# A change to a kernel

A Trainium2 kernel in Tile. Each change is traced through the code before it is run; then its result is given, and at the end why.

## The inputs

From the reference program:

~~~python
D_MODEL = 1024
BATCH = 1
SEQ = 256
DEPTH = 1
CTX_LEN = 256
GRID_W = 64
HEAD_DIM = 64
GQA_HEADS = 8
GQA_KV_HEADS = 2
GQA_GROUP = GQA_HEADS // GQA_KV_HEADS
DIFF_HEADS = 4
DIFF_V_DIM = 2 * HEAD_DIM
MIX_WIDTH = GQA_HEADS * HEAD_DIM + DIFF_HEADS * DIFF_V_DIM
A_Q_COLS = GQA_HEADS * HEAD_DIM
A_KV_COLS = GQA_KV_HEADS * HEAD_DIM
B_QK_COLS = DIFF_HEADS * 2 * HEAD_DIM
B_V_COLS = DIFF_HEADS * DIFF_V_DIM
QKV_COLS = A_Q_COLS + 2 * A_KV_COLS + 2 * B_QK_COLS + B_V_COLS
Q_BLOCK = 128
ROPE_THETA = 10000.0
N_EXPERTS = 32
TOP_K = 4
D_FF = D_MODEL
SWIGLU_ALPHA = 1.702
SWIGLU_LIMIT = 7.0
EXPERT_BLOCK = 128
N_MOD = 6
EPS = 1e-6
DEPTH_2 = 2
N_MIXERS = 2
N_RET = (DEPTH_2 + 1) // 2
N_S5 = DEPTH_2 // 2
RET_HEADS = 4
RET_DK = D_MODEL // RET_HEADS
RET_DV = 2 * RET_DK
RET_QK = RET_HEADS * RET_DK
RET_V = RET_HEADS * RET_DV
RET_PROJ = 2 * RET_QK + 2 * RET_V
RET_CHUNK = 128
ROPE_BASE = 10000.0
S5_GROUP = 16
S5_GROUPS = D_MODEL // S5_GROUP
S5_STATE = 64
def setup_inputs(seed=0):
    out = dict(first_inputs(seed))
    for name, value in second_inputs(seed + 1).items():
        if name != "x":
            out[name + "_2"] = value
    return out
def setup_inputs(seed=0):
    import zlib
    import numpy as np
    out = dict(_drawn_inputs(seed))
    spreads = {}
    factors = {'g_attn': 3.538,
     'gqa_q_norm': 8.0,
     'gqa_k_norm': 8.0,
     'b_router': 3.978,
     'b_in': 8.0,
     'b_out': 8.0,
     's5_lam_re_2': 64.0,
     's5_log_dt_2': 16.211,
     's5_b_re_2': 25.743,
     's5_b_im_2': 24.979,
     's5_c_re_2': 23.706,
     's5_c_im_2': 28.024,
     'ffn_conv_b_2': 5.172,
     'final_norm_g_2': 7.944,
     'diff_subln': 3.825,
     's5_lam_im_2': 5.839}
    for name, (base, spread) in spreads.items():
        noise = np.random.default_rng([zlib.crc32(name.encode()), seed]).standard_normal(out[name].shape)
        drawn = base * np.exp(spread * noise) if base else spread * noise
        out[name] = __import__('jax').numpy.asarray(drawn.astype(out[name].dtype))
    for name, factor in factors.items():
        out[name] = (out[name] * factor).astype(out[name].dtype)
    return out
~~~

## The kernel

This version passes the check below. Parts that the changes do not touch are left out, as marked.

~~~python
from contextlib import ExitStack
import concourse.bass as bass
import concourse.tile as tile
from concourse import mybir
from concourse._compat import with_exitstack
from concourse.masks import make_identity
F32 = mybir.dt.float32
F32R = mybir.dt.float32r
I32 = mybir.dt.int32
U32 = mybir.dt.uint32
ACTF = mybir.ActivationFunctionType
ALU = mybir.AluOpType
AX = mybir.AxisListType
PSUM = bass.MemoryType.PSUM
EPS = 1e-6
NSTAGE = 4
NADA = 2
NMORE = 3
AHEAD = 3
LOW = 500
# ... lines 21 to 28 left out
def bc(ap, dim, n):
    a = list(ap.ap)
    a.insert(dim, [0, n])
    return bass.AP(tensor=ap.tensor, offset=ap.offset, ap=a)
class Ctx:
    pass
class Stream:
    def __init__(self, nc, pool, n, width):
        self.nc, self.pool, self.n, self.width = nc, pool, n, width
        self.sources, self.tiles, self.more = [], {}, None
        self.issued = self.at = 0
        self.held = {}
    def add(self, srcs):
        self.sources += srcs
    def extend(self, pool, n, last):
        self.more = (pool, n, self.issued, last)
    def issue(self, done):
        while self.issued < len(self.sources):
# ... lines 47 to 52 left out
            held.append(i)
# ... lines 54 to 60 left out
    def get(self):
        self.issue(self.at)
        self.at += 1
        return self.tiles.pop(self.at - 1)
class Parts:
    def __init__(self, nc, stream, pool):
        self.nc, self.stream, self.pool = nc, stream, pool
        self.at, self.made, self.ready = 0, {}, 0
    def get(self):
        st = self.stream
        end = 2 * len(st.sources)
        while self.ready < min(self.at + AHEAD + 1, end):
            i, h = divmod(self.ready, 2)
            if h == 0:
                st.issue(i)
                self.raw = st.tiles.pop(i)
            w = self.raw[:, h * 1024:(h + 1) * 1024]
            hi = self.pool.tile([128, 1024], F32R, tag="hi", name="hi")
            lo = self.pool.tile([128, 1024], F32R, tag="lo", name="lo")
            self.nc.scalar.copy(out=hi, in_=w)
            self.nc.vector.tensor_tensor(out=lo, in0=w, in1=hi.bitcast(F32), op=ALU.subtract)
            self.made[self.ready] = (hi, lo)
            self.ready += 1
        st.issue(self.ready // 2)
        self.at += 1
# ... lines 86 to 99 stand in the diff
            for i in cols:
                e.tensor_scalar(out=y[:, i], in0=t[:, i], scalar1=-3.0 * c * c, scalar2=y[:, i], op0=ALU.add, op1=ALU.mult)
        else:
            e.tensor_tensor(out=t, in0=y, in1=y, op=ALU.mult)
            e.tensor_tensor(out=t, in0=t, in1=x, op=ALU.mult)
            e.tensor_scalar(out=t, in0=t, scalar1=-3.0 * c * c, scalar2=None, op0=ALU.add)
            e.tensor_tensor(out=y, in0=y, in1=t, op=ALU.mult)
        c = -2.0 * c ** 3
    e.tensor_scalar(out=y, in0=y, scalar1=1.0 / c, scalar2=None, op0=ALU.mult)
    return y
class Columns:
    def __init__(self, g, cond, out, bias, scales):
        self.g, self.cond, self.out, self.bias, self.scales = g, cond, out, bias, scales
        self.n, self.pool, self.acc = 0, None, None
    def step(self, bank=None):
        g = self.g
        v = g.nc.vector
        blk, h = divmod(self.n % 4, 2)
        if self.n % 4 == 0:
            self.acc = self.pool.tile([128, 1024], F32, tag="acc2", name="acc2")
        dst = self.acc[:, blk * 512:(blk + 1) * 512]
        for k in range(4):
            if k % 2 == 0:
                w = g.wa.get()
            cc = self.cond[:, h * 4 + k:h * 4 + k + 1]
            wk = w[:, k % 2 * 512:(k % 2 + 1) * 512]
            if h == 0 and k == 0:
                v.tensor_scalar(out=dst, in0=wk, scalar1=cc, scalar2=None, op0=ALU.mult)
            else:
                v.scalar_tensor_tensor(out=dst, in0=wk, scalar=cc, in1=dst, op0=ALU.mult, op1=ALU.add)
        self.n += 1
        if self.n % 4 == 0:
            grp = self.n // 4 - 1
            b = bank()
            for m in range(8):
                g.nc.tensor.matmul(out=b[:, m:m + 1], lhsT=self.acc[:, m * 128:(m + 1) * 128], rhs=g.ones[:, :1], start=True, stop=True)
            o = self.out[:, grp * 8:grp * 8 + 8]
            v.tensor_tensor(out=o, in0=b[:, :8], in1=self.bias[:, grp * 8:grp * 8 + 8], op=ALU.add)
            if grp in self.scales:
                v.tensor_scalar(out=o, in0=o, scalar1=1.0, scalar2=None, op0=ALU.add)
def three(pe, o, w, j, a, k, first, last):
    sl = slice(j * 128, (j + 1) * 128)
# ... lines 142 to 148 stand in the diff
            b = bank()
        o = b[:, d % 2 * 256:d % 2 * 256 + 256]
        for k in range(nk):
            if at % 8 == 0:
                w = g.ws.get()
            three(g.nc.tensor, o, w, at % 8, a, k, k == 0, k == nk - 1)
            at += 1
# ... lines 156 to 161 stand in the diff
            g.nc.tensor.matmul(out=o[:, t:t + 1], lhsT=sq[:, k, t * 128:(t + 1) * 128], rhs=g.ones[:, :1], start=(k == 0), stop=(k == n - 1))
def spread(g, pool, r, o):
    d = pool.tile([128, 2, 128], F32, tag="dgs", name="dgs")
    for t in range(2):
        g.nc.vector.tensor_scalar(out=d[:, t], in0=g.ident, scalar1=r[:, t:t + 1], scalar2=None, op0=ALU.mult)
    g.nc.tensor.matmul(out=o, lhsT=g.ones, rhs=d.rearrange("p a b -> p (a b)"), start=True, stop=True)
def attention_block(tc, g):
    nc, A, ws = tc.nc, g.A, g.ws
    v, s, pe = nc.vector, nc.scalar, nc.tensor
    xT1 = g.xT1
    with ExitStack() as es:
        g.wa.pool = es.enter_context(tc.tile_pool(name="wada", bufs=NADA, side="right"))
        s5p = es.enter_context(tc.tile_pool(name="s5p", bufs=1, side="right"))
        ps = es.enter_context(tc.tile_pool(name="ps1", bufs=6, space=PSUM))
        pss = es.enter_context(tc.tile_pool(name="ps1s", bufs=1, space=PSUM))
        sm = es.enter_context(tc.tile_pool(name="sm1", bufs=2))
        c1 = es.enter_context(tc.tile_pool(name="c1", bufs=1))
        def bank(name="b"):
            return ps.tile([128, 512], F32, tag="b", name=name)
        es_h = ExitStack()
        ph = es_h.enter_context(tc.tile_pool(name="ph", bufs=1, side="right"))
        es_x = ExitStack()
        px = es_x.enter_context(tc.tile_pool(name="px", bufs=1, side="right"))
# ... lines 185 to 200 left out
        s.activation(out=e, in_=cv, func=ACTF.Exp, scale=-1.0)
# ... lines 202 to 205 left out
        for b4 in range(4):
            pm = bank("pm")
            for h in range(2):
                w = g.w1.get()
# ... lines 210 to 213 left out
            s.copy(out=row, in_=pm[:2, :])
# ... lines 215 to 217 left out
        mod = c1.tile([128, 16, 2], F32, name="mod")
        v.tensor_tensor(out=mod, in0=pt[:, :32].rearrange("p (m j) -> p m j", j=2),
                        in1=bc(g.pv("b_ada")[:, :16], 2, 2), op=ALU.add)
        v.tensor_scalar(out=mod[:, 8:], in0=mod[:, 8:], scalar1=1.0, scalar2=None, op0=ALU.add)
        v.tensor_tensor(out=mod[:, 8:], in0=mod[:, 8:], in1=bc(g.pv("g_attn"), 2, 2), op=ALU.mult)
        xT = px.tile([128, 8, 512], F32, name="xT")
        ss = c1.tile([128, 4], F32, name="ss")
        toks = [xr[:, 0], xr[:, 1], ct[:, 0], ct[:, 1]]
        for i, t in enumerate(toks):
            s.activation(out=xT[:, 2 * i:2 * i + 2].rearrange("p a b -> p (a b)"), in_=t, func=ACTF.Square, accum_out=ss[:, i:i + 1])
        rs = rsqrt(nc, c1, ss, 4, 1.0 / 1024, "r0")
# ... lines 229 to 231 left out
        for k in range(8):
# ... lines 233 to 235 left out
            s.copy(out=xT[:, k], in_=b)
        for k in range(0, 8, 2):
# ... lines 238 to 240 left out
            s.copy(out=xT1[:, k:k + 2], in_=b.rearrange("p (k t) -> p k t", k=2))
        hh = ph.tile([128, 8, 512], F32R, name="hh")
        hl = ph.tile([128, 8, 512], F32R, name="hl")
        for k in range(8):
            for j in range(2):
                sl = slice(j * 256, (j + 1) * 256)
                s.activation(out=hh[:, k, sl], in_=xT[:, k, sl], func=ACTF.Identity,
                             scale=mod[:, 8 + k, j:j + 1], bias=mod[:, k, j:j + 1])
                v.tensor_scalar(out=xT[:, k, sl], in0=xT[:, k, sl], scalar1=mod[:, 8 + k, j:j + 1],
                                scalar2=mod[:, k, j:j + 1], op0=ALU.mult, op1=ALU.add)
            v.tensor_tensor(out=hl[:, k], in0=xT[:, k], in1=hh[:, k].bitcast(F32), op=ALU.subtract)
        es_x.close()
        g.ada1 = ada = Columns(g, cs[:, 0], g.mod1, g.pv("b_ada")[:, 16:], (2,))
        ada.pool = g.cst
        todo = [16]
        def ada_step(n=1):
            for _ in range(min(n, todo[0])):
                with tc.high_priority(offset=-LOW):
                    ada.step(lambda: pss.tile([128, 512], F32, tag="s", name="pss"))
                todo[0] -= 1
        es_a = es.enter_context(ExitStack())
        pa = es_a.enter_context(tc.tile_pool(name="pa", bufs=1))
        es_t = ExitStack()
        tp = es_t.enter_context(tc.tile_pool(name="tp", bufs=2))
# ... lines 265 to 273 left out
        def rotated(src, out, C, S, nh):
            t1 = tp.tile([128, 512], F32, tag="t1", name="t1", bufs=1)
            t2 = tp.tile([128, 512], F32, tag="t2", name="t2", bufs=1)
            n = nh * 64
            x4 = src.rearrange("p (a h i) -> p a h i", h=2, i=16)
            o4 = t2[:, :n].rearrange("p (a h i) -> p a h i", h=2, i=16)
            S4 = bc(S, 1, nh).rearrange("p n (a h i) -> p n a h i", h=2, i=16)
            v.tensor_tensor(out=t1[:, :n].rearrange("p (n d) -> p n d", d=64),
                            in0=src.rearrange("p (n d) -> p n d", d=64), in1=bc(C, 1, nh), op=ALU.mult)
            for hf in range(2):
                v.tensor_tensor(
                    out=o4[:, :, hf].rearrange("p (n a) i -> p n a i", a=2),
                    in0=x4[:, :, 1 - hf].rearrange("p (n a) i -> p n a i", a=2),
                    in1=S4[:, :, :, hf], op=ALU.mult)
            if out is None:
                out = t1[:, :n]
            v.tensor_tensor(out=out, in0=t1[:, :n], in1=t2[:, :n], op=ALU.add)
            return out
# ... lines 292 to 303 left out
        def project(n, toks):
            bs = {t: bank() for t in toks}
# ... lines 306 to 319 left out
        bs = project(256, (0, 1, 2, 3))
# ... lines 321 to 336 left out
        bs = project(512, (0, 1))
# ... lines 338 to 347 left out
        bs = project(512, (0, 1, 2, 3))
# ... lines 349 to 357 left out
        bs = project(512, (0, 1, 2, 3))
        for t in range(4):
            s.copy(out=vt[:, (t + 2) % 4, 128:], in_=bs[t])
        bs = project(512, (0, 1))
# ... lines 362 to 384 left out
        at = es.enter_context(tc.tile_pool(name="at", bufs=2))
# ... lines 386 to 389 left out
        def soft(b, scale):
            m = at.tile([128, 1], F32, tag="m", name="m")
            v.tensor_reduce(out=m, in_=b, axis=AX.X, op=ALU.max)
            nm = at.tile([128, 1], F32, tag="nm", name="nm")
# ... lines 394 to 471 left out
        with tc.high_priority(offset=-2 * LOW):
# ... lines 473 to 477 left out
        g.ada.pool = g.cst
        for i in range(8):
            with tc.high_priority(offset=-3 * LOW):
                g.ada.step(lambda: pss.tile([128, 512], F32, tag="s", name="pss"))
def router(tc, g, mp, rp, ps):
    nc, A = tc.nc, g.A
    v, s, pe = nc.vector, nc.scalar, nc.tensor
    def bank(name="b"):
        return ps.tile([128, 512], F32, tag="b", name=name)
    hT = rp.tile([128, 8, 256], F32, name="hT")
    sq = rp.tile([128, 8, 256], F32, name="rsq")
    sc = rp.tile([128, 8], F32, name="rsc")
    v.tensor_tensor(out=sc, in0=g.mod1[:, 16:24], in1=g.pv("g_ffn"), op=ALU.mult)
    R = bank()
# ... lines 492 to 502 left out
    g.gate = mp.tile([128, 2, 32], F32, name="gate")
    sel = rp.tile([128, 2, 32], F32, name="sel")
    for t in range(2):
# ... lines 506 to 516 left out
        nm = rp.tile([128, 1], F32, tag=f"nm{t}", name="nm")
# ... lines 518 to 523 left out
        for j in range(4):
            oh = sel[:, t] if j == 0 else rp.tile([128, 32], F32, tag=f"oh{t}", name="oh")
# ... lines 526 to 549 left out
    oh = rp.tile([128, 32], F32, name="coh")
# ... lines 551 to 588 left out
    s.copy(out=gT, in_=b[:32, :256])
# ... lines 590 to 595 left out
def experts(tc, g, mp):
    nc, ws = tc.nc, g.ws
    v, s, pe = nc.vector, nc.scalar, nc.tensor
    NT = 33
    with ExitStack() as es:
# ... lines 601 to 603 left out
        ws.stream.extend(es.enter_context(tc.tile_pool(name="mw", bufs=NMORE)), NMORE, 13 + 33 * 12 - 2)
        ph = es.enter_context(tc.tile_pool(name="pH", bufs=1, space=PSUM))
        pT = es.enter_context(tc.tile_pool(name="pT", bufs=2, space=PSUM))
        py = es.enter_context(tc.tile_pool(name="pY", bufs=2, space=PSUM))
# ... lines 608 to 612 left out
        def gather_sel(e0):
            S = m2.tile([128, 2, 128], F32, tag="S", name="S")
# ... lines 615 to 637 left out
        def up(e, st):
            k, half = divmod(st, 2)
# ... lines 640 to 656 left out
        def bias(e, half):
# ... lines 658 to 660 left out
        def glu(e, what):
            t0, t1 = hT[e, 0], hT.get((e, 1))
# ... lines 663 to 665 left out
                hT[e, 2] = mb.tile([128, 8, 64], F32, tag="sg", name="sg")
# ... lines 667 to 680 left out
                gq[e] = m2.tile([128, 2, 128], F32, tag="gs", name="gs")
# ... lines 682 to 691 left out
        def down(e, k):
            if k == 0:
                yb[e] = [py.tile([128, 512], F32, tag="y", name="yb") for _ in range(2)]
# ... lines 695 to 713 left out
        gb, fb, gq, yb, sb = {}, {}, {}, {}, {}
        gather_sel(0)
        for half in range(2):
# ... lines 717 to 748 left out
def leftovers(tc, g):
    nc, A = tc.nc, g.A
    v, s, pe = nc.vector, nc.scalar, nc.tensor
    with ExitStack() as es:
        lp = es.enter_context(tc.tile_pool(name="lp", bufs=1))
        ps = es.enter_context(tc.tile_pool(name="psl", bufs=4, space=PSUM))
# ... lines 755 to 759 left out
        sg = lp.tile([128, 256], F32, name="lsg")
        oh = lp.tile([128, 32], F32, name="loh")
# ... lines 762 to 828 left out
def angles(tc, g, pool, tp):
# ... lines 830 to 901 left out
    v.tensor_tensor(out=g.fc[:, 1], in0=g.fc[:, 1], in1=tmp, op=ALU.subtract)
    v.tensor_tensor(out=g.fc, in0=g.fc, in1=bc(den, 1, 2), op=ALU.mult)
def s5_powers(tc, g, c, tp):
# ... lines 905 to 910 left out
    for lv in range(6):
        n = 1 << lv
        er, ei = (bc(g.e4[:, lv, j, q0:q0 + 16], 2, n) for j in range(2))
# ... lines 914 to 916 left out
        for o, a, b, op in ((X, x, er, ALU.mult), (t, y, ei, ALU.mult), (X, X, t, ALU.subtract),
                            (Y, x, ei, ALU.mult), (t, y, er, ALU.mult), (Y, Y, t, ALU.add)):
            v.tensor_tensor(out=o, in0=a, in1=b, op=op)
    nc.sync.dma_start(out=g.s5E[c], in_=E)
def s5_parts(tc, g, c, tp, ps):
# ... lines 922 to 931 left out
    fr, fi = (bc(g.fc[:, j, q0:q0 + 4], 2, 16) for j in range(2))
# ... lines 933 to 935 left out
    def powers(u, i0, n, x0, x1, ap, neg):
        ar, ai = (bc(ap[:, :, j, q0:q0 + 4], 3, 16) for j in range(2))
        y0, y1 = bc(x0, 1, n), bc(x1, 1, n)
# ... lines 939 to 941 left out
        tt(u0, u0, t[:, :n], ALU.subtract)
        tt(u1, ar, y1, ALU.mult)
        tt(t[:, :n], ai, y0, ALU.mult)
        if neg:
            u1, tn = (x.rearrange("p n q f -> p (n q f)") for x in (u1, t[:, :n]))
            v.scalar_tensor_tensor(out=u1, in0=u1, scalar=-1.0, in1=tn, op0=ALU.mult, op1=ALU.subtract)
        else:
            tt(u1, u1, t[:, :n], ALU.add)
    R = tp.tile([128, 2, 4, 4, 2, 16], F32, tag="s5R", name="s5R")
    nc.gpsimd.memset(R, 0.0)
# ... lines 952 to 957 left out
    tt(b0, b0, t[:, 0], ALU.subtract)
# ... lines 959 to 962 left out
    with tc.high_priority():
        for j in range(2):
            for h in range(2):
                r = slice(64 * h, 64 * h + 64)
                s.copy(out=R[r, j, :, :, h].rearrange("p q s f -> p s q f"), in_=u[r, j])
    u = tp.tile([128, 2, 4, 4, 16], F32, tag="s5u", name="s5u")
    powers(u, 0, 4, cr, ci, g.ap[:, 1:], True)
    with tc.high_priority():
        for j in range(2):
            for h in range(2):
                r = slice(64 * h, 64 * h + 64)
                ca = CA[j].rearrange("p q (n h f) -> p n q h f", n=5, h=2)[r, :, :, h]
                s.activation(out=ca[:, 0], in_=bcin[r, 2 + j], func=ACTF.Copy, scale=1.0 - 2.0 * j)
                s.copy(out=ca[:, 1:], in_=u[r, j])
        for j in range(2):
            b = ps()
            for q in range(4):
                pe.transpose(out=b[:, q * 128:(q + 1) * 128], in_=R[:, j, q].rearrange("p s h f -> p (s h f)"), identity=g.ident)
            s.copy(out=RT[:, :, j], in_=b.rearrange("p (q m) -> p q m", q=4))
        nc.sync.dma_start(out=g.s5dram[c][:, :2304], in_=o)
        b = ps()
        for q in range(4):
            for j in range(2):
                pe.matmul(out=b[:32, q * 128:(q + 1) * 128], lhsT=R[:, j, q, 3].rearrange("p h f -> p (h f)"), rhs=CA[j][:, q, :128],
                          start=(j == 0), stop=(j == 1))
        K = tp.tile([32, 4, 4, 32], F32, tag="s5K", name="s5K")
        s.copy(out=K, in_=b[:32].rearrange("p (q n m) -> p q n m", q=4, n=4))
        dd = tp.tile([32, 4, 32], F32, tag="s5d", name="s5d")
        tt(dd, bc(g.ident[:32, :32], 1, 4), bc(g.s5d[:, q0:q0 + 4], 2, 32), ALU.mult)
        tt(K[:, :, 0], K[:, :, 0], dd, ALU.add)
        for st in range(4):
            s.copy(out=T[32 * st:32 * st + 32, :, 32 * st:128], in_=K[:, :, :4 - st].rearrange("p q n m -> p q (n m)"))
        nc.sync.dma_start(out=g.s5dram[c][:, 2304:], in_=T.rearrange("p q n -> p (q n)"))
def second_block(tc, g, out):
    nc, A, ws, ada = tc.nc, g.A, g.ws, g.ada
    v, s, pe = nc.vector, nc.scalar, nc.tensor
# ... lines 999 to 1030 stand in the diff
            pe.transpose(out=b[:, j * 128:(j + 1) * 128], in_=g.yacc[:, j % 2, (k + j // 2) * 128:(k + j // 2 + 1) * 128], identity=g.ident)
        for j in range(2):
            x = xT[:, k + j]
# ... lines 1034 to 1061 stand in the diff
            w = ws.get()
            for t in range(2):
                tsl = slice(t * 128, (t + 1) * 128)
                for k in range(2):
                    kk = 2 * u + k
                    for i, (x, y) in enumerate(((a[0], w[0]), (a[0], w[1]), (a[1], w[0]))):
# ... lines 1068 to 1083 stand in the diff
                s.activation(out=cv, in_=gt, func=ACTF.Identity, scale=cw[:, 44 + i:45 + i], bias=g.pv("conv_b")[:, l * 22 + i:l * 22 + i + 1])
                v.scalar_tensor_tensor(out=cv[:, 1:], in0=gt[:, :255], scalar=cw[:, 22 + i:23 + i], in1=cv[:, 1:], op0=ALU.mult, op1=ALU.add)
                v.scalar_tensor_tensor(out=cv[:, 2:], in0=gt[:, :254], scalar=cw[:, i:i + 1], in1=cv[:, 2:], op0=ALU.mult, op1=ALU.add)
                sg = f2.tile([128, 256], F32, tag="sg", name="sg")
                s.activation(out=sg, in_=cv, func=ACTF.Sigmoid)
                v.tensor_tensor(out=cv, in0=b[:, :256], in1=cv, op=ALU.mult)
                v.tensor_tensor(out=cv, in0=cv, in1=sg, op=ALU.mult)
# ... lines 1091 to 1123 stand in the diff
                              start=(c == 0), stop=(c == 1))
            v.tensor_tensor(out=sd[:, 0], in0=b[:, :256], in1=dec[:, h], op=ALU.mult)
            v.tensor_tensor(out=sd[:, 1, 128:], in0=b[:, 256:384], in1=dec[:, h, :128], op=ALU.mult)
            st = r2.tile([128, 2, 6], F32, tag="st", name="st")
# ... lines 1128 to 1184 stand in the diff
        uT = p5.tile([128, 8, 256], F32, name="uT")
        U = p5.tile([128, 32, 64], F32, name="U")
        M = p5.tile([128, 2, 4, 64], F32, name="M")
        v.memset(M, 0.0)
        U4 = U.rearrange("p (c q) j -> p q c j", q=4)
        u4 = uT.rearrange("p c (j s) -> p s c j", s=4)
        y4 = tm.tile([128, 8, 256], F32, tag="sq", name="y4", bufs=1).rearrange("p a (q j) -> p (a q) j", j=64)
# ... lines 1192 to 1198 stand in the diff
                s.copy(out=uT[:, d:d + 2], in_=b.rearrange("p (a t) -> p a t", a=2))
        def shuffle(half):
            cs = slice(4 * half, 4 * half + 4)
            for qq in range(4):
                for st in range(4):
                    (s.copy if (qq + st) % 2 else v.tensor_copy)(out=U4[32 * st:32 * st + 32, qq, cs], in_=u4[32 * qq:32 * qq + 32, st, cs])
        def outputs(half):
            cs = slice(4 * half, 4 * half + 4)
            for qq in range(4):
                for st in range(4):
                    (s.copy if (qq + st) % 2 else v.tensor_copy)(out=u4[32 * qq:32 * qq + 32, st, cs], in_=yv[32 * st:32 * st + 32, qq, cs])
            for h in range(2):
                sl = slice(4 * half + 2 * h, 4 * half + 2 * h + 2)
                s.copy(out=hh[:, sl], in_=uT[:, sl])
                v.tensor_tensor(out=hl[:, sl], in0=uT[:, sl], in1=hh[:, sl].bitcast(F32), op=ALU.subtract)
        def core5(c):
            o = q5.tile([128, S5W], F32, tag="s5i", name="s5i")
            nc.sync.dma_start(out=o, in_=g.s5dram[c])
            E = q5.tile([128, 2, 4, 64], F32, tag="s5e", name="s5e")
            nc.sync.dma_start(out=E, in_=g.s5E[c // 4][:, :, c % 4 * 4:c % 4 * 4 + 4])
            RT = o[:, 0:1024].rearrange("p (q i m) -> p q i m", q=4, i=2)
            CA = [o[:, 1024 + 640 * i:1664 + 640 * i].rearrange("p (q n) -> p q n", q=4) for i in range(2)]
            T = o[:, 2304:2816].rearrange("p (q n) -> p q n", q=4)
            Ec, Es = (E[:, i].rearrange("p q j -> p (q j)") for i in range(2))
# ... lines 1223 to 1229 stand in the diff
            b3 = b.rearrange("p (i x) -> p i x", i=2)
            t1 = q5.tile([128, 2, 256], F32, tag="t1", name="t1")
            t2 = q5.tile([128, 2, 256], F32, tag="t2", name="t2")
            v.tensor_tensor(out=t1, in0=b3, in1=bc(Ec, 1, 2), op=ALU.mult)
            v.tensor_tensor(out=t2, in0=b3, in1=bc(Es, 1, 2), op=ALU.mult)
            z = q5.tile([128, 2, 256], F32, tag="z", name="z", bufs=1)
            v.tensor_tensor(out=t1[:, 0], in0=t1[:, 0], in1=t2[:, 1], op=ALU.add)
            v.tensor_tensor(out=t1[:, 1], in0=t1[:, 1], in1=t2[:, 0], op=ALU.subtract)
            for i in range(2):
                v.tensor_tensor_scan(out=z[:, i], data0=m, data1=t1[:, i], initial=0.0, op0=ALU.mult, op1=ALU.add)
            v.tensor_tensor(out=t1, in0=z, in1=bc(Ec, 1, 2), op=ALU.mult)
            v.tensor_tensor(out=t2, in0=z, in1=bc(Es, 1, 2), op=ALU.mult)
            S = q5.tile([128, 2, 4, 64], F32, tag="S", name="S")
            nc.gpsimd.memset(S[:, :, :, 0:1], 0.0)
            t1q, t2q = (t.rearrange("p i (q j) -> p i q j", q=4)[:, :, :, :63] for t in (t1, t2))
# ... lines 1245 to 1251 stand in the diff
                for i in range(2):
# ... lines 1253 to 1259 stand in the diff
                s.activation(out=t, in_=t, func=ACTF.Sigmoid, scale=2.0 * 0.7978845608028654)
                v.tensor_tensor(out=yf, in0=yb[0], in1=t, op=ALU.mult)
        inputs(0)
# ... lines 1263 to 1267 left out
        for c in range(2, 4):
            core5(c)
        outputs(0)
# ... lines 1271 to 1301 stand in the diff
                pe.transpose(out=b[:, k * 128:(k + 1) * 128], in_=xT[:, 4 * h + k, t * 128:(t + 1) * 128], identity=g.ident)
            v.scalar_tensor_tensor(out=o[:, h * 512:(h + 1) * 512], in0=b, scalar=r[:, t:t + 1], in1=gf[:, h * 512:(h + 1) * 512], op0=ALU.mult, op1=ALU.mult)
        nc.sync.dma_start(out=out[t * 128:(t + 1) * 128, :], in_=o)
    es.close()
@with_exitstack
def tile_body(ctx, tc, A, out, dbg=None, stop=3):
    nc = tc.nc
    g = Ctx()
    g.A, g.dbg, g.nc = A, dbg, nc
# ... lines 1311 to 1315 left out
    g.ws, g.w1, g.wa = Parts(nc, st, wsp), Stream(nc, wst, NSTAGE, 2048), Stream(nc, None, NADA, 1024)
# ... lines 1317 to 1334 left out
        st.add([rw[j] for j in (h, 4 + h, 8 + 2 * h, 9 + 2 * h, 16 + 2 * h, 17 + 2 * h)])
# ... lines 1336 to 1342 left out
    def dump(nm, t):
        nc.sync.dma_start(out=dbg[nm], in_=t)
    g.dump = dump
# ... lines 1346 to 1354 left out
    es_x = g.es_x = ExitStack()
# ... lines 1356 to 1364 left out
    if stop >= 3:
        g.c2 = cst.tile([128, 8], F32, name="c2")
        e = cst.tile([128, 8], F32, name="c2e")
        nc.scalar.activation(out=e, in_=g.pv("c_2"), func=ACTF.Exp, scale=-1.0)
# ... lines 1369 to 1374 left out
        g.ada = Columns(g, g.c2, mod2, g.pv("ada_b"), (1, 4, 7, 10))
# ... lines 1376 to 1380 left out
    with ExitStack() as es:
        mp = es.enter_context(tc.tile_pool(name="mp", bufs=1))
# ... lines 1383 to 1391 left out
        with ExitStack() as er:
            rp = er.enter_context(tc.tile_pool(name="rp", bufs=1))
            ps = er.enter_context(tc.tile_pool(name="ps2", bufs=4, space=PSUM))
            g.bout = rp.tile([32, 1024], F32, name="bout")
            nc.scalar.dma_start(out=g.bout, in_=A["b_out"])
            router(tc, g, mp, rp, ps)
            if dbg:
                dump("gate", g.gate)
                dump("rk", g.rk)
# ... lines 1401 to 1410 left out
def host_arrays(inputs):
# ... lines 1412 to 1420 left out
    I = {k: np.asarray(a) for k, a in inputs.items()}
# ... lines 1422 to 1448 left out
    bs = [I[f"s5_{n}_2"][0].reshape(8, 4, 2, 64, 16).transpose(0, 2, 3, 1, 4).reshape(8, 128, 4, 16) for n in ("b_re", "b_im")]
# ... lines 1450 to 1469 left out
    dec = np.where(df >= 0, np.exp(lg[:, None, None] * np.maximum(df, 0)), 0.0) / 16.0
# ... lines 1471 to 1477 left out
    C = np.stack([c, c], axis=2).reshape(2, 128, 64)
    S = np.stack([-s, s], axis=2).reshape(2, 128, 64)
# ... lines 1480 to 1485 left out
    for nm, a in parts:
# ... lines 1487 to 1490 left out
def kernel(**inputs):
# ... lines 1492 to 1496 left out
    A = {k[3:-5]: nc.dram_tensor(k, a.shape, mybir.dt.from_np(a.dtype), kind="ExternalInput").ap() for k, a in arrays.items()}
# ... lines 1498 to 1502 left out
~~~

## The check

Each version is built for the chip and then run in the instruction-level simulator with its race detector on. The run must end, and the outputs must be finite and agree with the reference within bounds. A version can fail by a data race, a semaphore race, a deadlock, NaN or inf, wrong values, a read of memory that it has not written, or a refusal by the build. The simulator fills memory that was never written with NaN and refuses most reads of bytes that still belong to an earlier tile. Tile gives a tile its slot at its first write; tiles of one tag take their slots in the order in which the code first writes them, while other ready work may be reordered; a deadlock over slots is found when the kernel is built.

## Change 1, to the kernel above

~~~diff
--- before.py
+++ after.py
@@ -86,14 +86,15 @@
         return self.made.pop(self.at - 1)
 def rsqrt(nc, pool, ss, n, scale, tag, e=None):
     v, e = nc.vector, e or nc.gpsimd
-    x = pool.tile([128, n], F32, tag=tag + "x", name="rsx")
+    x = ss if scale is None else pool.tile([128, n], F32, tag=tag + "x", name="rsx")
     y = pool.tile([128, n], F32, tag=tag + "y", name="rsy")
     t = pool.tile([128, n], F32, tag=tag + "t", name="rst")
-    v.tensor_scalar(out=x, in0=ss, scalar1=scale, scalar2=EPS, op0=ALU.mult, op1=ALU.add)
+    if scale is not None:
+        v.tensor_scalar(out=x, in0=ss, scalar1=scale, scalar2=EPS, op0=ALU.mult, op1=ALU.add)
     v.tensor_scalar(out=y.bitcast(I32), in0=x.bitcast(I32), scalar1=-0.5, scalar2=float(0x5F3759DF), op0=ALU.mult, op1=ALU.add)
     c = 1.0
     for _ in range(3):
-        if n <= 2:
+        if n <= 4:
             cols = [slice(i, i + 1) for i in range(n)]
             for i in cols:
                 e.tensor_scalar(out=t[:, i], in0=y[:, i], scalar1=y[:, i], scalar2=x[:, i], op0=ALU.mult, op1=ALU.mult)
@@ -142,7 +143,7 @@
     pe.matmul(out=o, lhsT=w[0][:, sl], rhs=a[0][:, k], start=first, stop=False)
     pe.matmul(out=o, lhsT=w[0][:, sl], rhs=a[1][:, k], start=False, stop=False)
     pe.matmul(out=o, lhsT=w[1][:, sl], rhs=a[0][:, k], start=False, stop=last)
-def residual(g, bank, xT, nk, a, gate, sq=None):
+def residual(g, bank, xT, nk, a, gate, sq=None, then=None):
     at, w = 0, None
     for d in range(8):
         if d % 2 == 0:
@@ -156,6 +157,8 @@
         g.nc.vector.scalar_tensor_tensor(out=xT[:, d], in0=o, scalar=gate[:, d:d + 1], in1=xT[:, d], op0=ALU.mult, op1=ALU.add)
         if sq is not None:
             g.nc.scalar.activation(out=sq[:, d], in_=xT[:, d], func=ACTF.Square)
+        if then is not None:
+            then(d)
 def column_sums(g, o, sq, n=8):
     for t in range(2):
         for k in range(n):
@@ -999,32 +1002,78 @@
     es = ExitStack()
     b2 = es.enter_context(tc.tile_pool(name="b2", bufs=1))
     tm = es.enter_context(tc.tile_pool(name="tm", bufs=2))
-    ps = es.enter_context(tc.tile_pool(name="ps3", bufs=8, space=PSUM))
+    psb = es.enter_context(tc.tile_pool(name="ps3", bufs=4, space=PSUM))
+    psc = es.enter_context(tc.tile_pool(name="ps3c", bufs=3, space=PSUM))
+    pss = es.enter_context(tc.tile_pool(name="ps3s", bufs=1, space=PSUM))
     def bank(name="b"):
-        return ps.tile([128, 512], F32, tag="b", name=name)
+        return psb.tile([128, 512], F32, tag="b", name=name)
+    def core_bank(name="c"):
+        return psc.tile([128, 512], F32, tag="c", name=name)
+    def small_bank(name="s"):
+        return pss.tile([128, 512], F32, tag="s", name=name)
+    def ada_step():
+        with tc.high_priority(offset=-LOW):
+            ada.step(small_bank)
     xT = g.xT1
     g.wa = g.wa2
     g.wa.pool = es.enter_context(tc.tile_pool(name="wada2", bufs=NADA))
     hh = b2.tile([128, 8, 256], F32R, name="h2h")
     hl = b2.tile([128, 8, 256], F32R, name="h2l")
-    def squares():
+    def squares(tag="sq"):
         return tm.tile([128, 8, 256], F32, tag="sq", name="sq", bufs=1)
+    def spread_to(r, tag="R"):
+        b = small_bank()
+        spread(g, tm, r, b[:, :256])
+        R = tm.tile([128, 256], F32, tag=tag, name="R", bufs=1)
+        s.copy(out=R, in_=b[:, :256])
+        return R
     def inverse(sq, tag="n"):
-        b = bank()
+        b = small_bank()
         column_sums(g, b, sq)
-        return rsqrt(nc, tm, b[:, :2], 2, 1.0 / 1024, tag)
-    def modulated(r, sc, sh):
-        R = bank()
-        spread(g, tm, r, R[:, :256])
+        return rsqrt(nc, tm, b[:, :2], 2, 1.0 / 1024, tag, v)
+    def modulated(R, sc, sh):
         for k in range(8):
-            y = tm.tile([128, 256], F32, tag="mody", name="mody", bufs=3)
-            v.scalar_tensor_tensor(out=y, in0=xT[:, k], scalar=sc[:, k:k + 1], in1=R[:, :256], op0=ALU.mult, op1=ALU.mult)
+            y = tm.tile([128, 256], F32, tag="mody", name="mody", bufs=2)
+            v.scalar_tensor_tensor(out=y, in0=xT[:, k], scalar=sc[:, k:k + 1], in1=R, op0=ALU.mult, op1=ALU.mult)
             s.activation(out=hh[:, k], in_=y, func=ACTF.Identity, bias=sh[:, k:k + 1])
             v.scalar_tensor_tensor(out=hl[:, k], in0=y, scalar=sh[:, k:k + 1], in1=hh[:, k].bitcast(F32), op0=ALU.add, op1=ALU.subtract)
+    class Early:
+        def __init__(self, sc, sh):
+            self.es = ExitStack()
+            pool = self.es.enter_context(tc.tile_pool(name="early", bufs=1, side="right"))
+            self.sc = sc
+            self.h = pool.tile([128, 8, 258], F32R, name="eh")
+            self.l = pool.tile([128, 8, 258], F32R, name="el")
+            c = (slice(None), slice(None), slice(256, 258))
+            s.copy(out=self.h[c], in_=bc(sh, 2, 2))
+            v.tensor_tensor(out=self.l[c], in0=bc(sh, 2, 2), in1=self.h[c].bitcast(F32), op=ALU.subtract)
+        def put(self, k):
+            sck = self.sc[:, k:k + 1]
+            s.activation(out=self.h[:, k, :256], in_=xT[:, k], func=ACTF.Copy, scale=sck)
+            v.scalar_tensor_tensor(out=self.l[:, k, :256], in0=xT[:, k], scalar=sck, in1=self.h[:, k, :256].bitcast(F32),
+                                   op0=ALU.mult, op1=ALU.subtract)
+        def products(self):
+            self.b = []
+            for i in range(4):
+                b = bank()
+                chunks8(b[:, :258], (self.h, self.l))
+                self.b.append(b)
+            self.es.close()
+        def out(self, i, R, o):
+            b = self.b[i]
+            t = tm.tile([128, 1], F32, tag="ecol", name="ecol", bufs=4)
+            s.copy(out=t, in_=b[:, 256:257])
+            v.tensor_tensor(out=o, in0=b[:, :256], in1=R, op=ALU.mult)
+            s.activation(out=o, in_=o, func=ACTF.Identity, bias=t)
+    def chunks8(o, a):
+        w = ws.get()
+        for k in range(8):
+            three(pe, o, w, k, a, k, k == 0, k == 7)
     mod = ada.out[:, :48]
     gf = g.pv("g_final")
     es_s = ExitStack()
     sq, sq2 = squares(), es_s.enter_context(tc.tile_pool(name="sq2", bufs=1)).tile([128, 8, 256], F32, name="sq2")
+    early = Early(mod[:, 8:16], mod[:, 0:8])
     for k in range(0, 8, 2):
         b = bank()
         for j in range(4):
@@ -1034,28 +1083,25 @@
             v.scalar_tensor_tensor(out=x, in0=b[:, j * 256:(j + 1) * 256], scalar=g.mod1[:, 24 + k + j:25 + k + j], in1=x, op0=ALU.mult, op1=ALU.add)
             s.activation(out=sq[:, k + j], in_=x, func=ACTF.Square)
             s.activation(out=x, in_=x, func=ACTF.Copy, scale=gf[:, k + j:k + j + 1])
+            early.put(k + j)
             s.activation(out=sq2[:, k + j], in_=x, func=ACTF.Square)
-    r1 = inverse(sq, "f")
-    b = bank()
-    column_sums(g, b, sq2)
+    b = small_bank()
+    column_sums(g, b, sq)
+    column_sums(g, b[:, 2:4], sq2)
+    q = tm.tile([128, 4], F32, tag="r1q", name="r1q")
+    v.tensor_scalar(out=q[:, 0:2], in0=b[:, 0:2], scalar1=1.0 / 1024, scalar2=EPS, op0=ALU.mult, op1=ALU.add)
+    v.tensor_scalar(out=q[:, 2:4], in0=q[:, 0:2], scalar1=EPS, scalar2=None, op0=ALU.mult)
+    v.scalar_tensor_tensor(out=q[:, 2:4], in0=b[:, 2:4], scalar=1.0 / 1024, in1=q[:, 2:4], op0=ALU.mult, op1=ALU.add)
     es_s.close()
-    q = tm.tile([128, 2], F32, tag="r1q", name="r1q")
-    v.tensor_tensor(out=q, in0=r1, in1=r1, op=ALU.mult)
-    v.tensor_tensor(out=q, in0=b[:, :2], in1=q, op=ALU.mult)
-    r2 = rsqrt(nc, tm, q, 2, 1.0 / 1024, "n")
-    v.tensor_tensor(out=r2, in0=r1, in1=r2, op=ALU.mult)
-    modulated(r2, mod[:, 8:16], mod[:, 0:8])
-    R = bank()
-    spread(g, tm, r1, R[:, :256])
-    for k in range(8):
-        v.tensor_tensor(out=xT[:, k], in0=R[:, :256], in1=xT[:, k], op=ALU.mult)
+    r = rsqrt(nc, tm, q, 4, None, "f", v)
+    early.products()
+    R = spread_to(r[:, 2:4])
+    modulated(R, mod[:, 8:16], mod[:, 0:8])
+    R1 = spread_to(r[:, 0:2], "R1")
+    with tc.high_priority(offset=-LOW):
+        for k in range(8):
+            v.tensor_tensor(out=xT[:, k], in0=R1, in1=xT[:, k], op=ALU.mult)
     g.es_x.close()
-    if g.dbg:
-        g.dump("x2T", xT)
-    def chunks8(o, a):
-        w = ws.get()
-        for k in range(8):
-            three(pe, o, w, k, a, k, k == 0, k == 7)
     def by_token(a):
         bs = [bank() for _ in range(2)]
         for u in range(4):
@@ -1068,16 +1114,30 @@
                         pe.matmul(out=bs[t], lhsT=x[:, kk, tsl], rhs=y[:, k * 512:(k + 1) * 512],
                                   start=(kk == 0 and i == 0), stop=(kk == 7 and i == 2))
         return bs
-    def ffn(l, mod, between):
+    def next_norm(sc, sh):
+        early, sq = Early(sc, sh), squares()
+        return early, sq
+    def normed(early, sq, sc, sh):
+        r = inverse(sq)
+        early.products()
+        R = spread_to(r)
+        modulated(R, sc, sh)
+        return R
+    def ffn(l, mod, early, R, between, last):
         with ExitStack() as ef:
             fp = ef.enter_context(tc.tile_pool(name=f"ffn{l}", bufs=1))
             f2 = ef.enter_context(tc.tile_pool(name=f"ffn{l}t", bufs=2))
             ah = fp.tile([128, 22, 256], F32R, name="ah")
             al = fp.tile([128, 22, 256], F32R, name="al")
             for i in range(22):
-                b = bank()
-                chunks8(b[:, :256], (hh, hl))
-                chunks8(b[:, 256:], (hh, hl))
+                if i < 2:
+                    b = f2.tile([128, 512], F32, tag="eo", name="eo")
+                    early.out(2 * i + 1, R, b[:, 256:])
+                    early.out(2 * i, R, b[:, :256])
+                else:
+                    b = bank()
+                    chunks8(b[:, :256], (hh, hl))
+                    chunks8(b[:, 256:], (hh, hl))
                 cw = g.pv("conv_w")[:, l * 66:(l + 1) * 66]
                 gt = b[:, 256:]
                 cv = f2.tile([128, 256], F32, tag="cv", name="cv")
@@ -1091,33 +1151,43 @@
                 s.copy(out=ah[:, i], in_=cv)
                 v.tensor_tensor(out=al[:, i], in0=cv, in1=ah[:, i].bitcast(F32), op=ALU.subtract)
                 between(i)
-            sq = squares()
-            residual(g, bank, xT, 22, (ah, al), mod[:, 40:48], sq)
-        return sq
+            return last((ah, al))
     with ExitStack() as er:
         rp = er.enter_context(tc.tile_pool(name="ret", bufs=1))
-        r2 = er.enter_context(tc.tile_pool(name="ret2", bufs=2))
-        dec = rp.tile([128, 4, 256], F32, name="dec")
+        es_r = ExitStack()
+        r2 = es_r.enter_context(tc.tile_pool(name="ret2", bufs=1))
+        dec = r2.tile([128, 4, 256], F32, name="dec")
         nc.scalar.dma_start(out=dec, in_=A["cst_decay"])
         oh = rp.tile([128, 16, 256], F32R, name="oh")
         ol = rp.tile([128, 16, 256], F32R, name="ol")
-        kept = {}
-        def rotated(nm):
-            b = bank()
-            chunks8(b[:, :256], (hh, hl))
-            chunks8(b[:, 256:], (hh, hl))
+        def rotated(nm, first=None):
+            if first is None:
+                b = bank()
+                chunks8(b[:, :256], (hh, hl))
+                chunks8(b[:, 256:], (hh, hl))
+            else:
+                b = r2.tile([128, 512], F32, tag="eo" + nm, name="eo")
+                for a in range(2):
+                    early.out(first + a, R, b[:, a * 256:(a + 1) * 256])
             b3 = b.rearrange("p (a t) -> p a t", a=2)
             t1 = o = r2.tile([128, 2, 256], F32, tag=nm, name=nm)
-            t2 = r2.tile([128, 2, 256], F32, tag="t2", name="t2", bufs=1)
+            t2 = r2.tile([128, 2, 256], F32, tag="t2", name="t2")
             v.tensor_tensor(out=t1, in0=b3, in1=bc(g.rcos, 1, 2), op=ALU.mult)
             v.tensor_tensor(out=t2, in0=b3, in1=bc(g.rsin, 1, 2), op=ALU.mult)
             v.tensor_tensor(out=o[:, 0], in0=t1[:, 0], in1=t2[:, 1], op=ALU.subtract)
             v.tensor_tensor(out=o[:, 1], in0=t2[:, 0], in1=t1[:, 1], op=ALU.add)
             return o
-        def core(h):
-            q, k, vs, gs = kept.pop(h)
-            sd = r2.tile([128, 2, 256], F32, tag="sd", name="sd", bufs=1)
-            b = bank()
+        for h in range(4):
+            q = rotated("q", 0 if h == 0 else None)
+            k = rotated("k", 2 if h == 0 else None)
+            ada_step()
+            vs = r2.tile([128, 2, 512], F32, tag="vs", name="vs")
+            bs = by_token((hh, hl))
+            for t in range(2):
+                s.copy(out=vs[:, t], in_=bs[t])
+            ada_step()
+            sd = r2.tile([128, 2, 256], F32, tag="sd", name="sd")
+            b = core_bank()
             for m in range(2):
                 for c in range(2):
                     pe.matmul(out=b[:, m * 256:m * 256 + 256 - m * 128], lhsT=k[:, c, m * 128:(m + 1) * 128], rhs=q[:, c, m * 128:],
@@ -1128,57 +1198,49 @@
             mv = r2.tile([128, 2, 2], F32, tag="mv", name="mv")
             ob = []
             for t in range(2):
-                o = bank()
+                o = core_bank()
                 ob.append(o)
                 for m in range(t + 1):
                     pe.matmul(out=o, lhsT=sd[:, m, t * 128:(t + 1) * 128], rhs=vs[:, m], start=(m == 0), stop=(m == t))
                 v.bn_stats(out=st[:, t], in_=o)
                 v.bn_aggr(out=mv[:, t], in_=st[:, t])
-            r = rsqrt(nc, r2, mv[:, :, 1], 2, 1.0, "g")
+            r = rsqrt(nc, r2, mv[:, :, 1], 2, 1.0, "g", v)
+            gs = r2.tile([128, 2, 512], F32, tag="gs", name="gs")
+            bs = by_token((hh, hl))
             for t in range(2):
-                y = r2.tile([128, 512], F32, tag="y", name="y", bufs=1)
+                s.activation(out=gs[:, t], in_=bs[t], func=ACTF.Sigmoid)
+                v.tensor_tensor(out=gs[:, t], in0=bs[t], in1=gs[:, t], op=ALU.mult)
+            for t in range(2):
+                y = r2.tile([128, 512], F32, tag="y", name="y", bufs=2)
                 v.tensor_scalar(out=y, in0=ob[t], scalar1=mv[:, t, 0:1], scalar2=r[:, t:t + 1], op0=ALU.subtract, op1=ALU.mult)
                 v.tensor_tensor(out=y, in0=y, in1=gs[:, t], op=ALU.mult)
-                b = bank()
+                b = core_bank()
                 for j in range(4):
                     pe.transpose(out=b[:, j * 128:(j + 1) * 128], in_=y[:, j * 128:(j + 1) * 128], identity=g.ident)
                 b3 = b.rearrange("p (j n) -> p j n", j=4)
                 d = (slice(None), slice(4 * h, 4 * h + 4), slice(t * 128, (t + 1) * 128))
                 s.copy(out=oh[d], in_=b3)
                 v.tensor_tensor(out=ol[d], in0=b3, in1=oh[d].bitcast(F32), op=ALU.subtract)
-        for h in range(4):
-            q = rotated("q")
-            k = rotated("k")
-            ada.step(bank)
-            vs = r2.tile([128, 2, 512], F32, tag="vs", name="vs")
-            bs = by_token((hh, hl))
-            for t in range(2):
-                s.copy(out=vs[:, t], in_=bs[t])
-            ada.step(bank)
-            if h >= 1:
-                core(h - 1)
-            gs = r2.tile([128, 2, 512], F32, tag="gs", name="gs", bufs=1)
-            bs = by_token((hh, hl))
-            for t in range(2):
-                s.activation(out=gs[:, t], in_=bs[t], func=ACTF.Sigmoid)
-                v.tensor_tensor(out=gs[:, t], in0=bs[t], in1=gs[:, t], op=ALU.mult)
-            kept[h] = (q, k, vs, gs)
-            ada.step(bank)
-            ada.step(bank)
-        core(3)
-        sq = squares()
-        residual(g, bank, xT, 16, (oh, ol), mod[:, 16:24], sq)
-    if g.dbg:
-        g.dump("x3T", xT)
+            ada_step()
+            ada_step()
+            ada_step()
+        es_r.close()
+        sc, sh = mod[:, 32:40], mod[:, 24:32]
+        early, sq = next_norm(sc, sh)
+        residual(g, bank, xT, 16, (oh, ol), mod[:, 16:24], sq, early.put)
+    R = normed(early, sq, sc, sh)
     def between0(i):
-        if i < 16 and i % 2 == 0:
-            ada.step(bank)
-    modulated(inverse(sq), mod[:, 32:40], mod[:, 24:32])
-    sq = ffn(0, mod, between0)
-    if g.dbg:
-        g.dump("x4T", xT)
+        if i < 16:
+            ada_step()
+    gate = mod[:, 40:48]
     mod = ada.out[:, 48:]
-    modulated(inverse(sq), mod[:, 8:16], mod[:, 0:8])
+    sc, sh = mod[:, 8:16], mod[:, 0:8]
+    def last0(a):
+        early, sq = next_norm(sc, sh)
+        residual(g, bank, xT, 22, a, gate, sq, early.put)
+        return early, sq
+    early, sq = ffn(0, mod, early, R, between0, last0)
+    R = normed(early, sq, sc, sh)
     with ExitStack() as e5:
         p5 = e5.enter_context(tc.tile_pool(name="s5m", bufs=1))
         q5 = e5.enter_context(tc.tile_pool(name="s5t", bufs=2))
@@ -1192,7 +1254,11 @@
         yv = y4.rearrange("p (c q) j -> p q c j", q=4)
         yb = {}
         def inputs(half):
-            for d in range(4 * half, 4 * half + 4, 2):
+            if half == 0:
+                for d in range(4):
+                    early.out(d, R, uT[:, d])
+                return
+            for d in range(4, 8, 2):
                 b = bank()
                 chunks8(b[:, :256], (hh, hl))
                 chunks8(b[:, 256:], (hh, hl))
@@ -1223,7 +1289,7 @@
             m = M[:, c % 2]
             s.copy(out=m[:, :, 1:], in_=bc(g.m4[:, 4 * c:4 * c + 4], 2, 63))
             m = m.rearrange("p q j -> p (q j)")
-            b = bank()
+            b = core_bank()
             for q in range(4):
                 for i in range(2):
                     pe.matmul(out=b[:, i * 256 + q * 64:i * 256 + q * 64 + 64], lhsT=RT[:, q, i], rhs=U[:, 4 * c + q], start=True, stop=True)
@@ -1245,7 +1311,7 @@
             v.tensor_tensor(out=S[:, 0, :, 1:], in0=t1q[:, 0], in1=t2q[:, 1], op=ALU.subtract)
             v.tensor_tensor(out=S[:, 1, :, 1:], in0=t2q[:, 0], in1=t1q[:, 1], op=ALU.add)
             if c % 2 == 0:
-                yb[0] = bank()
+                yb[0] = core_bank()
             for q in range(4):
                 yo = yb[0][:, (c % 2 * 4 + q) * 64:(c % 2 * 4 + q) * 64 + 64]
                 pe.matmul(out=yo, lhsT=T[:, q], rhs=U[:, 4 * c + q], start=True, stop=False)
@@ -1253,7 +1319,7 @@
                     pe.matmul(out=yo, lhsT=CA[i][:, q, 32:], rhs=S[:, i, q], start=False, stop=(i == 1))
             if c % 2 == 1:
                 yf = y4[:, 8 * (c // 2):8 * (c // 2) + 8].rearrange("p q j -> p (q j)")
-                t = q5.tile([128, 512], F32, tag="g1", name="g1", bufs=1)
+                t = q5.tile([128, 512], F32, tag="t2", name="g1")
                 s.activation(out=t, in_=yb[0], func=ACTF.Square)
                 v.tensor_scalar(out=t, in0=t, scalar1=0.044715, scalar2=1.0, op0=ALU.mult, op1=ALU.add)
                 v.tensor_tensor(out=t, in0=yb[0], in1=t, op=ALU.mult)
@@ -1271,31 +1337,32 @@
         for c in range(4, 8):
             core5(c)
         outputs(1)
-        if g.dbg:
-            g.dump("gelu", uT)
-        for i in range(8):
-            ada.step(bank)
-        sq = squares()
+        sc, sh = mod[:, 32:40], mod[:, 24:32]
+        early, sq = next_norm(sc, sh)
         for d in range(8):
             b = bank()
             chunks8(b[:, :256], (hh, hl))
             chunks8(b[:, 256:], (hh, hl))
-            sg = q5.tile([128, 256], F32, tag="sg", name="sg")
+            sg = q5.tile([128, 2, 256], F32, tag="t1", name="sg")[:, 0]
             s.activation(out=sg, in_=b[:, 256:], func=ACTF.Sigmoid)
             v.tensor_tensor(out=sg, in0=b[:, :256], in1=sg, op=ALU.mult)
             v.scalar_tensor_tensor(out=xT[:, d], in0=sg, scalar=mod[:, 16 + d:17 + d], in1=xT[:, d], op0=ALU.mult, op1=ALU.add)
             s.activation(out=sq[:, d], in_=xT[:, d], func=ACTF.Square)
-            ada.step(bank)
-    if g.dbg:
-        g.dump("x5T", xT)
-    modulated(inverse(sq), mod[:, 32:40], mod[:, 24:32])
-    gfp = es.enter_context(tc.tile_pool(name="gfp", bufs=1, side="right"))
+            early.put(d)
+            if d < 4:
+                ada_step()
+    R = normed(early, sq, sc, sh)
+    gfp = es.enter_context(tc.tile_pool(name="gfp", bufs=1))
     gf = gfp.tile([128, 1024], F32, name="gf")
     nc.scalar.dma_start(out=gf, in_=A["final_g"].partition_broadcast(128))
-    sq = ffn(1, mod, lambda i: None)
-    r = inverse(sq, "z")
+    def last1(a):
+        sq = squares()
+        residual(g, bank, xT, 22, a, mod[:, 40:48], sq)
+        return sq
+    sq = ffn(1, mod, early, R, lambda i: None, last1)
+    r = inverse(sq)
     for t in range(2):
-        o = tm.tile([128, 1024], F32, tag="fo", name="fo")
+        o = gfp.tile([128, 1024], F32, tag="fo", name="fo", bufs=2)
         for h in range(2):
             b = bank()
             for k in range(4):
~~~

### Trace

1. Inventory, in the diff's order.
 - `rsqrt`: `scale=None` makes `x = ss`; the per-column form now covers n up to 4.
 - `residual`: a hook `then(d)` after the write of `xT[:, d]`.
 - `second_block`: PSUM pools become 4 (`b`) + 3 (`c`) + 1 (`s`). Adds `spread_to`, `Early` (`eh`, `el`, [128,8,258], right side), and `ada_step` at lowered priority; `chunks8` moves up.
 - First norm: sums in four columns of one small bank, `rsqrt` with n=4.
 - `ffn`: i<2 fed from SBUF tag `eo`; `last` runs the residual.
 - Retention: `ret2` at bufs=1, core inline, five `ada_step` per head.
 - S5: `inputs(0)` from `early.out`; core banks; tags `t1`, `t2` shared.
 - `gfp` moves left and holds `fo`; dumps go.

2. PSUM size: 4+3+1 = 8 banks of [128,512] F32, exactly the eight that the Trainium skill's PSUM page gives. An early product writes `b[:, :258]`, 1032 bytes, inside one 2 KiB bank.

3. First norm algebra. Before: r1 = rsqrt(S1/1024+eps), r2 = rsqrt(r1²·S2/1024+eps), used as r1·r2. That product is rsqrt(S2/1024 + eps/r1²), and 1/r1² = S1/1024+eps. The new `q[:, 0:2]` is S1/1024+eps; `q[:, 2:4]` is eps times that, plus S2/1024. So `r[:, 2:4]` is the product and `r[:, 0:2]` is r1. `modulated` now reads `xT` not yet multiplied by r1, with R the full product, and the `R1` multiply follows in program order. The values agree.

4. Does sharing one small bank among four sums break accumulation? `column_sums` finishes all 8 k of one column before the next `start`. A later start clears bits, not data (PSUM page), and no closed column accumulates again. All four survive. The `q` operation has one PSUM input, `b[:, 2:4]`; its other tensor is SBUF.

5. `Early` algebra. `put` stores x·sc as high and low parts in columns 0..255; the constructor stores sh in 256 and 257. The products give W·(x·sc) and W·sh. `out` copies column 256 to `ecol`, multiplies columns 0..255 by R, and adds `ecol` as bias: R·W(x·sc)+W·sh, the same as W applied to the modulated input. Every column of `eh` and `el` is written before `products`: k=0..7 come from the four pairs, from `then(0..7)`, or from d=0..7.

6. Is `put` placed after the final value of `xT[:, k]`? In the first loop it follows the multiply by `gf`; in `residual` and S5 it follows the `scalar_tensor_tensor` into `xT`. It is in `residual` and S5; in the first loop the `R1` multiply still follows, which is right there because R is the full product.

7. Weight order. `products` takes stream parts 0..3. Retention head 0 formerly took q0,q1,k0,k1: now `rotated("q", 0)` uses 0,1 and `rotated("k", 2)` uses 2,3. In ffn, chunk 2i goes to `b[:, :256]` and 2i+1 to `b[:, 256:]`, as `chunks8` did. S5 puts d in `uT[:, d]` for 0..3, then matmuls resume at d=4. Residual parts are taken before `products`, as before. In each head q, k, vs, gs stay in that order, the core taking none. No shift arises.

8. Ada steps against readers. Eight earlier steps finish groups 0 and 1, which the first `Early` needs. Retention: 5×4=20, total 28, groups 0..6; the next norm needs 3 and 4, its own residual 2. ffn0 adds 16, total 44, groups to 10; its gate is group 5, and `last0` needs `mod2` groups 6 and 7. S5 needs 8, 9 and 10, all present. d=0..3 gives 48, group 11, read as the gate in `last1`. The old total was 8+16+8+16 = 48. Every column is written first.

9. Can four held `b` banks deadlock? After the first `products`, `modulated` and `spread_to` take no `b`. Head 0 frees four through `out` before `by_token` asks for two. ffn frees four at i=0,1 before the `bank()` at i=2; S5 frees four in `inputs(0)` before d=4. No cycle.

10. Core banks. Per head: scores, o0, o1, then the transpose for t=0, which takes the scores slot freed by `sd`; t=1 takes a slot after y0 or after the first transpose is read. S5: b(c0), yb, b(c1), then b(c2) in the slot of b(c0). Three suffice.

11. Small bank, bufs=1. Does a low-priority ada step block `inverse`? It can delay it, but its acc, weights and bank depend only on earlier work. The slot after `inverse` frees once `rsqrt` has formed x. Delay only.

12. `ret2` at bufs=1: head 1's `q` waits for head 0's score matmuls, `vs` for the o matmuls, and `gs` for both `y`. Each reader precedes the new writer. `eoq` and `eok` are single uses. In S5, g1 takes the third `t2` tile when c=1, after t2(c0) has its last reader in S(c0). `sg` in `t1` starts after the cores.

13. Lifetimes. `early.es` closes after the last matmul is written, and `out` reads only PSUM, `R`, `ecol` and its own output `o`. `R` (bufs=1) is replaced only in the next `normed`, after all four outs. The right stack nests: early closes before `g.es_x`. `sq2` closes on top of the left stack; `es_r` closes inside `er`. `last0` reads `sc` and `sh` at call time, still those of groups 7 and 6.

14. Operands. `rsqrt` on GpSimd touches SBUF columns only (`x`, `y` and `t`, `x` being formed by `v`); the calls in `second_block` pass `v`. Elsewhere `out` pairs one PSUM input with SBUF `R`.

15. Space. Early costs 2·8·258·4 = 16,512 bytes. Against it go `fo` (8,192 in `tm`), one `mody` (1,024), and in S5 `g1` and `sg` (4,096); `R` and `R1` add 2,048. S5 with early rises by about 5 KB over its own old total. ffn0 rises by about 13 KB, but from a start well below the old retention peak. Constants and weight-pool sizes are in left-out lines, so the total cannot be formed.

16. Weighing. Values, order, group counts and slots close. The riskiest new access is the read of banks held across `normed` and `modulated`; the four `early.out` calls before the next `bank()` close it. The open risk is SBUF space in S5. The forecast is a pass.

Verdict before the run: it passes the check (chance of passing: 82 in 100).

### Result

The version passed the check.

## Why change 1 passed

A near version read memory that it had not written, or went out of bounds:

~~~text
RuntimeError: Attempt to read data for sbuf tensor mod2_77 (id: 12) accessed memory that's uninitialized
~~~

From that version to this one:

~~~diff
--- before.py
+++ after.py
@@ -1224,4 +1224,5 @@
             ada_step()
             ada_step()
+            ada_step()
         es_r.close()
         sc, sh = mod[:, 32:40], mod[:, 24:32]
@@ -1230,5 +1231,5 @@
     R = normed(early, sq, sc, sh)
     def between0(i):
-        if i < 16 and i % 2 == 0:
+        if i < 16:
             ada_step()
     gate = mod[:, 40:48]
@@ -1337,6 +1338,4 @@
             core5(c)
         outputs(1)
-        for i in range(8):
-            ada_step()
         sc, sh = mod[:, 32:40], mod[:, 24:32]
         early, sq = next_norm(sc, sh)
@@ -1351,5 +1350,6 @@
             s.activation(out=sq[:, d], in_=xT[:, d], func=ACTF.Square)
             early.put(d)
-            ada_step()
+            if d < 4:
+                ada_step()
     R = normed(early, sq, sc, sh)
     gfp = es.enter_context(tc.tile_pool(name="gfp", bufs=1))
~~~

The forecast held because every `mod2` column is written before its first read, now that `early.put(d)` reads the scale inside the loop.

One group of 8 columns needs four steps of `Columns.step`. In the S5 part, `sc = mod[:, 32:40]` over `ada.out[:, 48:]` is columns 80..87, group 10, which needs 44 steps. The passing version has 8 earlier steps, 5×4 = 20 in retention and 16 from `if i < 16:`, which is 44 before `early.put(0)`. The last four, under `if d < 4:`, finish group 11 for the gate `mod[:, 40:48]` in `last1`.

The near version had 8+16+8+8 = 40 at that point. Groups 0..9 were done, so the constructor's `sh` (group 9) was written, but `put(0)` reads column 80, and its group would finish only after the `ada_step()` of d=3. The message names `mod2_77` as uninitialized but not the reading instruction; `put(0)` is the likely one. The kernel before the change read that scale in `modulated`, after the whole d loop and 48 steps.

The rule, that memory must be written before it is read, comes from the check and the message; the counts come from the code.

On a chip. No chip run of this version is shown, and a pass in the simulator leaves that open.

The trace in hindsight. Step 8 decided it: it counted 28, 44 and 48 steps and matched them to groups 3 and 4, 6 and 7, 8 to 10, and 11. The recount agrees. Step 16 nevertheless named the held banks as the riskiest access, while the near version broke on the `mod2` count that step 8 had closed. Step 15 rested on left-out sizes: its S5 rise of about 5 KB and ffn0 rise of about 13 KB recount correctly, but it did not sum the first norm, where `sq2`, `early` and `g.es_x` are open together. Step 13's right-side nesting of `g.es_x` also rests on unprinted lines. The pass settles the space doubt and the slot-order doubts of steps 9 to 12 for the build and simulator.

To carry over. When a change moves a read of incrementally produced columns into an earlier loop, count the producer steps finished before the first new read and compare them with the group that read needs.
